# A change to a kernel

A Trainium2 kernel in Tile for eight cores. Each change is traced through the code before it is run; then its result is given, and at the end why.

## The reference

~~~python
import math
import jax, jax.numpy as jnp
from jax import lax
import numpy as np
D_MODEL = 2048
BATCH = 1
SEQ = 256
DEPTH = 1
N_HEADS_A = 16
D_LAT = 256
D_HEAD_A = 128
D_ATTN = N_HEADS_A * D_HEAD_A
N_HEADS_IDX = 16
D_IDX = 64
TOPK_MAX = 256
Q_BLOCK = 128
D_RNN = 2048
N_BLK_RNN = 16
D_BLK_RNN = D_RNN // N_BLK_RNN
CONV_W = 4
LRU_C = 8.0
N_BUCKETS = 32
MAX_DIST = 128
ALPHA = (2 * DEPTH) ** 0.25
BETA = (8 * DEPTH) ** -0.25
LN_EPS = 1e-5
IN_SIZES = (N_HEADS_A * D_LAT, D_LAT, D_ATTN, N_HEADS_IDX * D_IDX, D_IDX, N_HEADS_IDX,
            D_RNN, D_RNN, D_MODEL, D_MODEL)
D_IN = sum(IN_SIZES)
SPLIT_POINTS = tuple(int(v) for v in np.cumsum(IN_SIZES)[:-1])
kernel_name = "hybrid_dsa_rglru_gated_deepnorm"
def _layernorm(x, g, b):
    xf = x.astype(jnp.float32)
    mu = jnp.mean(xf, axis=-1, keepdims=True)
    var = jnp.mean(jnp.square(xf - mu), axis=-1, keepdims=True)
    return ((xf - mu) * lax.rsqrt(var + LN_EPS)).astype(x.dtype) * g + b
def _rmsnorm(x, g):
    xf = x.astype(jnp.float32)
    return (xf * lax.rsqrt(jnp.mean(jnp.square(xf), axis=-1, keepdims=True) + LN_EPS)).astype(x.dtype) * g
def _t5_bucket(dist):
    n = jnp.maximum(dist, 0)
    max_exact = N_BUCKETS // 2
    nf = jnp.maximum(n, 1).astype(jnp.float32)
    large = max_exact + (jnp.log(nf / max_exact) / math.log(MAX_DIST / max_exact)
                         * (N_BUCKETS - max_exact)).astype(jnp.int32)
    large = jnp.minimum(large, N_BUCKETS - 1)
    return jnp.where(n < max_exact, n, large)
def _sparse_attention(q_lat, c_kv, q_idx, k_idx, w_idx, rel_bias, w_uv):
    B, T = q_lat.shape[:2]
    K = min(TOPK_MAX, T // 4)
    nb = T // Q_BLOCK
    key_pos = jnp.arange(T, dtype=jnp.int32)
    idx_scale = (D_IDX ** -0.5) * (N_HEADS_IDX ** -0.5)
    att_scale = D_LAT ** -0.5
    def blockify(a):
        return jnp.moveaxis(a.reshape((B, nb, Q_BLOCK) + a.shape[2:]), 1, 0)
    def one_block(args):
        qb, qib, wb, blk = args
        q_pos = blk * Q_BLOCK + jnp.arange(Q_BLOCK, dtype=jnp.int32)
        s = jax.nn.relu(jnp.einsum('bqhd,bsd->bqhs', qib, k_idx).astype(jnp.float32))
        score = jnp.einsum('bqhs,bqh->bqs', s, wb.astype(jnp.float32)) * idx_scale
        causal = key_pos[None, :] <= q_pos[:, None]
        score = jnp.where(causal[None], score, -jnp.inf)
        _, sel = lax.top_k(score, K)
        c_sel = jax.vmap(lambda c_b, i_b: c_b[i_b])(c_kv, sel)
        logits = jnp.einsum('bqhd,bqkd->bqhk', qb, c_sel).astype(jnp.float32) * att_scale
        dist = q_pos[None, :, None] - sel
        bias = rel_bias[_t5_bucket(dist)]
        logits = logits + jnp.moveaxis(bias, -1, 2).astype(jnp.float32)
        logits = jnp.where((dist >= 0)[:, :, None, :], logits, -jnp.inf)
        p = jax.nn.softmax(logits, axis=-1).astype(c_sel.dtype)
        o = jnp.einsum('bqhk,bqkd->bqhd', p, c_sel)
        o = jnp.einsum('bqhd,hde->bqhe', o, w_uv)
        return o.reshape(B, Q_BLOCK, D_ATTN)
    out = lax.map(one_block, (blockify(q_lat), blockify(q_idx), blockify(w_idx),
                              jnp.arange(nb, dtype=jnp.int32)))
    return jnp.moveaxis(out, 0, 1).reshape(B, T, D_ATTN)
def _rglru(xr, conv_w, conv_b, w_gate_a, b_gate_a, w_gate_x, b_gate_x, lru_lambda):
    B, T, _ = xr.shape
    xp = jnp.pad(xr, ((0, 0), (CONV_W - 1, 0), (0, 0)))
    xc = conv_b + sum(conv_w[k] * xp[:, k:k + T] for k in range(CONV_W))
    xb = xc.reshape(B, T, N_BLK_RNN, D_BLK_RNN)
    r = jax.nn.sigmoid(jnp.einsum('btnd,nde->btne', xb, w_gate_a).reshape(B, T, D_RNN) + b_gate_a)
    i = jax.nn.sigmoid(jnp.einsum('btnd,nde->btne', xb, w_gate_x).reshape(B, T, D_RNN) + b_gate_x)
    log_a = -LRU_C * r.astype(jnp.float32) * jax.nn.softplus(-lru_lambda.astype(jnp.float32))
    a = jnp.exp(log_a)
    mult = jnp.sqrt(-jnp.expm1(2.0 * log_a))
    mult = jnp.where(jnp.arange(T)[None, :, None] == 0, 1.0, mult)
    b = mult * (i * xc).astype(jnp.float32)
    def combine(left, right):
        a1, b1 = left
        a2, b2 = right
        return a1 * a2, a2 * b1 + b2
    _, h = lax.associative_scan(combine, (a, b), axis=1)
    return h.astype(xr.dtype)
def setup_float32(seed: int = 0) -> dict:
    key = jax.random.key(0)
    ks = jax.random.split(key, 18)
    f32 = jnp.float32
    nrm = lambda k, shape, s: jax.random.normal(k, shape, f32) * s
    u = jax.random.uniform(ks[9], (DEPTH, D_RNN), f32, 0.9, 0.999)
    p = u ** (1.0 / LRU_C)
    lru_lambda = jnp.log(p) - jnp.log1p(-p)
    return {
        "x": jax.random.normal(ks[0], (BATCH, SEQ, D_MODEL), f32),
        "w_in": nrm(ks[1], (DEPTH, D_MODEL, D_IN), D_MODEL ** -0.5),
        "kv_norm_g": 1.0 + nrm(ks[2], (DEPTH, D_LAT), 0.02),
        "w_uv": nrm(ks[3], (DEPTH, N_HEADS_A, D_LAT, D_HEAD_A), D_LAT ** -0.5),
        "w_branch_a": nrm(ks[4], (DEPTH, D_ATTN, D_MODEL), BETA * D_ATTN ** -0.5),
        "conv_w": nrm(ks[5], (DEPTH, CONV_W, D_RNN), CONV_W ** -0.5),
        "conv_b": nrm(ks[6], (DEPTH, D_RNN), 0.02),
        "w_gate_a": nrm(ks[7], (DEPTH, N_BLK_RNN, D_BLK_RNN, D_BLK_RNN), D_BLK_RNN ** -0.5),
        "b_gate_a": nrm(ks[8], (DEPTH, D_RNN), 0.02),
        "w_gate_x": nrm(ks[10], (DEPTH, N_BLK_RNN, D_BLK_RNN, D_BLK_RNN), D_BLK_RNN ** -0.5),
        "b_gate_x": nrm(ks[11], (DEPTH, D_RNN), 0.02),
        "lru_lambda": lru_lambda,
        "w_branch_b": nrm(ks[12], (DEPTH, D_RNN, D_MODEL), BETA * D_RNN ** -0.5),
        "rel_bias": nrm(ks[13], (N_BUCKETS, N_HEADS_A), 0.5),
        "w_out": nrm(ks[14], (DEPTH, D_MODEL, D_MODEL), BETA * D_MODEL ** -0.5),
        "ln_g": 1.0 + nrm(ks[15], (DEPTH, D_MODEL), 0.02),
        "ln_b": nrm(ks[16], (DEPTH, D_MODEL), 0.02),
    }
def reference_float32(x, w_in, kv_norm_g, w_uv, w_branch_a, conv_w, conv_b, w_gate_a, b_gate_a,
              w_gate_x, b_gate_x, lru_lambda, w_branch_b, rel_bias, w_out, ln_g, ln_b):
    B, T, _ = x.shape
    for l in range(DEPTH):
        proj = jnp.einsum('btd,dc->btc', x, w_in[l])
        (q_lat, c_kv, attn_gate, q_idx, k_idx, w_idx,
         x_rnn, rnn_gate, g_a, g_b) = jnp.split(proj, SPLIT_POINTS, axis=-1)
        q_lat = q_lat.reshape(B, T, N_HEADS_A, D_LAT)
        c_kv = _rmsnorm(c_kv, kv_norm_g[l])
        q_idx = q_idx.reshape(B, T, N_HEADS_IDX, D_IDX)
        attn = _sparse_attention(q_lat, c_kv, q_idx, k_idx, w_idx, rel_bias, w_uv[l])
        branch_a = jnp.einsum('btc,cd->btd', attn * jax.nn.silu(attn_gate), w_branch_a[l])
        h = _rglru(x_rnn, conv_w[l], conv_b[l], w_gate_a[l], b_gate_a[l],
                   w_gate_x[l], b_gate_x[l], lru_lambda[l])
        branch_b = jnp.einsum('btc,cd->btd', h * jax.nn.silu(rnn_gate), w_branch_b[l])
        merged = jax.nn.sigmoid(g_a) * branch_a + jax.nn.sigmoid(g_b) * branch_b
        sub = jnp.einsum('btd,de->bte', merged, w_out[l])
        x = _layernorm(ALPHA * x + sub, ln_g[l], ln_b[l])
    return x
_drawn_inputs = setup_float32
def setup_float32(seed=0):
    import zlib
    import numpy as np
    out = dict(_drawn_inputs(seed))
    spreads = {}
    factors = {'kv_norm_g': 8.0,
     'conv_b': 59.504,
     'w_gate_a': 32.112,
     'b_gate_a': 64.0,
     'b_gate_x': 64.0,
     'lru_lambda': 29.464,
     'rel_bias': 6.067,
     'ln_g': 7.535,
     'ln_b': 7.967,
     'w_gate_x': 8.0}
    for name, (base, spread) in spreads.items():
        noise = np.random.default_rng([zlib.crc32(name.encode()), seed]).standard_normal(out[name].shape)
        drawn = base * np.exp(spread * noise) if base else spread * noise
        out[name] = __import__('jax').numpy.asarray(drawn.astype(out[name].dtype))
    for name, factor in factors.items():
        out[name] = (out[name] * factor).astype(out[name].dtype)
    return out
def setup_inputs():
    return {k: jnp.asarray(v).astype(jnp.bfloat16) for k, v in setup_float32(0).items()}
def reference(**inputs):
    out = reference_float32(**{k: v.astype(jnp.float32) for k, v in inputs.items()})
    return jax.tree.map(lambda v: v.astype(jnp.bfloat16), out)
~~~

## The kernel

This version passes the check below. Parts that the changes do not touch are left out, as marked.

~~~python
import math
import numpy as np
import ml_dtypes
import concourse.bass as bass
from concourse import mybir
BF = mybir.dt.bfloat16
F32 = mybir.dt.float32
AF = mybir.ActivationFunctionType
OP = mybir.AluOpType
X = mybir.AxisListType.X
EIGHT = ("core_a", "core_b", "hbm")
GROUPS = [list(range(8))]
ALPHA = 2 ** 0.25
EPS = 1e-5
BIG = -1.0e30
TAKEN = -(2.0 ** 127)
Q_LAT, C_KV, A_GATE, Q_IDX, K_IDX, W_IDX, X_RNN, R_GATE, G_A, G_B = (
# ... lines 18 to 38 left out
    large = 16 + (np.log(nf / np.float32(16)) / np.float32(math.log(128 / 16)) * np.float32(16)).astype(np.int32)
    large = np.minimum(large, 31)
    return np.where(n < 16, n, large)
def _tables():
    bf = ml_dtypes.bfloat16
    hot = np.zeros((33, 512), np.float32)
    dist = 255 - np.arange(512)
    b = _bucket(dist)
    for m in range(512):
        if dist[m] >= 0:
            hot[b[m], m] = 16.0
        else:
            hot[32, m] = BIG
    causal = np.zeros((8, 32, 256), np.float32)
    keys = np.arange(256)
    for c in range(8):
        for i in range(32):
            q = (i // 16) * 128 + 16 * c + i % 16
            causal[c, i, keys > q] = BIG
    sel = np.zeros((128, 48), np.float32)
    for p in range(128):
        sel[p, p % 32] = 1.0
    for half in range(2):
        for par in range(2):
            for r in range(4):
                sel[64 + 2 * (4 * half + r) + par, 32 + r * 4 + half * 2 + par] = 1.0
    return hot.astype(bf), causal.reshape(256, 256).astype(bf), sel.astype(bf)
def kernel(tc, ins, outs):
    nc = tc.nc
    hot_np, causal_np, sel_np = _tables()
    hot_d = nc.inline_tensor(hot_np, name="hot_table")
    causal_d = nc.inline_tensor(causal_np, name="causal_table")
    sel_d = nc.inline_tensor(sel_np, name="sel_table")
    toep_d = nc.dram_tensor("toep_scratch", [2, 512], BF)
    pid = nc.sync.partition_id()
    with (
        tc.sbuf_pool(name="sb", bufs=1) as sb,
        tc.psum_pool(name="ptp", bufs=2) as ptp,
        tc.psum_pool(name="pmm", bufs=4) as pmm,
        tc.psum_pool(name="plg", bufs=2) as plg,
    ):
        cT = sb.tile([128, 2, 256], F32, name="cT")
        kw = sb.tile([80, 256], F32, name="kw")
        wq = sb.tile([80, 32], F32, name="wq")
        Q = sb.tile([64, 2, 8, 32], F32, name="Q")
        M = sb.tile([128, 2, 256], BF, name="M")
        H = sb.tile([128, 8, 2, 256], BF, name="H")
        A = [sb.tile([128, 8, 2, 128], BF, name=f"A{i}") for i in range(2)]
        G = [[sb.tile([128, 8, 128], BF, name=f"G{i}{j}") for j in range(2)] for i in range(2)]
        S = [sb.tile([128, 8, 6], F32, name=f"S{i}") for i in range(2)]
        Y = [sb.tile([128, 8, 256], BF, name=f"Y{i}") for i in range(2)]
        shared = [cT, kw, wq, Q, M, H, *A, *G[0], *G[1], *S, *Y]
        with (
            tc.collective(replica_groups=GROUPS, shared_outs=[t[:] for t in shared], sems=14) as cc,
            tc.manual_schedule(),
        ):
            s_e1, s_q, s_m, s_h, *s_rest = cc.sems
            s_a, s_s, s_y, s_g = s_rest[0:2], s_rest[2:4], s_rest[4:6], (s_rest[6:8], s_rest[8:10])
            w = ins["w_in"][0].rearrange("(k p) c -> p k c", p=128)
            xd = ins["x"][0].rearrange("(b p) d -> p b d", p=128)
            queue = []
            def cols(start, n, per=None):
                return w[:, :, bass.ds(pid * (per or n) + start, n)]
            def bulk(name, src, n=256, tag=None, parts=2):
                box = []
                k = 16 // parts
                def part(i):
                    if not box:
                        box.append(sb.tile([128, 16, n], BF, name=name, tag=tag or name))
                    return nc.sync.dma_start(out=box[0][:, i * k:(i + 1) * k, :], in_=src[:, i * k:(i + 1) * k, :])
                queue.extend((part, i) for i in range(parts))
                return box
            def pump(n, inst=None):
                for _ in range(n):
                    if queue:
                        f, i = queue.pop(0)
                        dma = f(i)
                        if inst is not None:
                            tc.add_manual_dep(dma.ins, inst.ins.name, mybir.DependencyInfo(mybir.DependencyClass.Sync, mybir.DependencyReason.DATA), reason="paced load")
            x_sb = [sb.tile([128, 2, 512], BF, name=f"x{c}") for c in range(4)]
# ... lines 119 to 126 stand in the diff
            w_ga = bulk("w_ga", cols(G_A, 256))
            wB = bulk("w_bb", ins["w_branch_b"][0].rearrange("(k p) c -> p k c", p=128), tag="w_xr")
            wA = bulk("w_ba", ins["w_branch_a"][0].rearrange("(k p) c -> p k c", p=128))
            wO = bulk("w_o", ins["w_out"][0].rearrange("(k p) c -> p k c", p=128), tag="w_ql0")
            xs = sb.tile([128, 2, 256], BF, name="xs")
            queue.append((lambda i: nc.sync.dma_start(out=xs[:], in_=xd[:, :, bass.ds(pid * 256, 256)]), 0))
            lngb = sb.tile([128, 2, 256], BF, name="lngb")
            for i, n in enumerate(("ln_g", "ln_b")):
                queue.append((lambda i, n=n: nc.sync.dma_start(out=lngb[:, i], in_=ins[n][0:1, :].to_broadcast([128, 256])), i))
            lam = sb.tile([128, 2], BF, name="lam")
            load_x(0)
            load_x(1)
            pump(2)
            load_x(2)
            pump(1)
            load_x(3)
            pump(1)
            nc.sync.dma_start(out=lam[:], in_=ins["lru_lambda"][0].rearrange("(b p) -> p b", p=128))
            pump(4)
            wga = sb.tile([128, 2, 128], BF, name="wga")
# ... lines 147 to 153 stand in the diff
            pump(1)
            causal = sb.tile([32, 256], BF, name="causal")
            nc.sync.dma_start(out=causal[:], in_=causal_d[bass.ds(pid * 32, 32), :])
            pump(2)
            wuv = sb.tile([128, 2, 2, 128], BF, name="wuv")
            rb = sb.tile([33, 2], BF, name="rb")
            hot = sb.tile([33, 512], BF, name="hot")
            sel = sb.tile([128, 48], BF, name="sel")
            ident = sb.tile([128, 128], BF, name="ident")
            nc.gpsimd.memset(ident[:], 1.0)
            nc.gpsimd.affine_select(out=ident[:], in_=ident[:], pattern=[[-1, 128]], compare_op=OP.is_equal,
                                    fill=0.0, base=0, channel_multiplier=1)
            pr = sb.tile([16, 128], BF, name="pr")
            nc.gpsimd.dma_start(out=pr[0:8], in_=ins["conv_w"][0].rearrange("k (b p) -> (k b) p", p=128))
            for i, n in enumerate(("conv_b", "b_gate_a", "b_gate_x")):
                nc.gpsimd.dma_start(out=pr[8 + 2 * i:10 + 2 * i], in_=ins[n][0].rearrange("(b p) -> b p", p=128))
            for u in range(2):
                nc.gpsimd.dma_start(out=pr[14 + u:15 + u], in_=ins["kv_norm_g"].rearrange("o (m u) -> u o m", u=2)[u])
            nc.gpsimd.memset(rb[:], 1.0)
            nc.gpsimd.dma_start(out=rb[0:32], in_=ins["rel_bias"][:, :])
            nc.gpsimd.dma_start(out=hot[:], in_=hot_d[:, :])
            nc.gpsimd.dma_start(out=sel[:], in_=sel_d[:, :])
            flip = sb.tile([128, 128], BF, name="flip")
            nc.gpsimd.memset(flip[:], 1.0)
            nc.gpsimd.affine_select(out=flip[:], in_=flip[:], pattern=[[1, 128]], compare_op=OP.is_equal,
                                    fill=0.0, base=-127, channel_multiplier=1)
            pw = sb.tile([128, 1], F32, name="pw")
            nc.gpsimd.memset(pw[:], -0.5)
            ones32 = sb.tile([128, 128], F32, name="ones32")
            nc.gpsimd.memset(ones32[:], 1.0)
            xp = sb.tile([128, 2, 260], F32, name="xp")
            nc.gpsimd.memset(xp[:, :, 0:3], 0.0)
            ones16 = sb.tile([128, 1], BF, name="ones16")
            nc.gpsimd.memset(ones16[:], 1.0)
            sel32 = sb.tile([128, 48], F32, name="sel32")
            warm = sb.tile([128, 256], BF, name="warm")
            nc.vector.memset(warm[:], 0.0)
            psd = plg.tile([128, 256], F32, name="lg")
            def spin(n):
                for _ in range(n):
                    nc.tensor.matmul(psd[:], lhsT=warm[:, 0:128], rhs=warm[:], start=True, stop=True)
            spin(12)
            sp4 = sb.tile([128, 2], F32, name="sp4")
            xT = sb.tile([128, 16, 256], BF, name="xT")
            psx = [pmm.tile([128, 256], F32, name="mm") for _ in range(2)]
            def turn_x(c):
                tp = ptp.tile([128, 4, 256], BF, name="tp")
                for kk in range(4):
                    for b in range(2):
                        nc.tensor.transpose(tp[:, kk, b * 128:(b + 1) * 128], x_sb[c][:, b, kk * 128:(kk + 1) * 128], ident[:])
                nc.vector.tensor_copy(xT[:, 4 * c:4 * c + 2, :], tp[:, 0:2])
                nc.scalar.copy(xT[:, 4 * c + 2:4 * c + 4, :], tp[:, 2:4])
            turn_x(0)
            for c in range(4):
                spin((6, 0, 0, 0)[c])
                if c < 3:
                    turn_x(c + 1)
                for j in range(2):
                    for k in range(4 * c, 4 * c + 4):
                        nc.tensor.matmul(psx[j][:], lhsT=w_xr[0][:, k, j * 128:(j + 1) * 128], rhs=xT[:, k, :], start=(k == 0), stop=(k == 15))
            def proj(lhsT, m=128, n=1, n2=0, mid=None):
                ps = pmm.tile([128, 256], F32, name="mm")
                for k in range(16):
                    inst = nc.tensor.matmul(ps[:m], lhsT=lhsT(k), rhs=xT[:, k, :], start=(k == 0), stop=(k == 15))
                    if k == 0:
                        pump(n, inst)
                    if k == 7:
                        pump(n2, inst)
                        if mid:
                            mid()
                return ps
            def half(box, j):
                return lambda k: box[0][:, k, j * 128:(j + 1) * 128]
            for j in range(2):
                nc.scalar.copy(xp[:, j, 3:259], psx[j][:])
            nc.scalar.activation(sp4[:], lam[:], AF.Softplus, scale=-1.0)
            nc.scalar.mul(sp4[:], sp4[:], 4.0)
            nc.scalar.activation(warm[:, 0:1], warm[:, 0:1], AF.Tanh)
            tpp = ptp.tile([128, 16], BF, name="tp")
            nc.tensor.transpose(tpp[:], pr[:], ident[0:16, 0:16])
            prT = sb.tile([128, 16], F32, name="prT")
            nc.vector.tensor_copy(prT[:], tpp[:])
            hb = sb.tile([128, 4], F32, name="hb")
            nc.vector.tensor_scalar(hb[:], prT[:, 10:14], 0.5, None, OP.mult)
            xc = sb.tile([128, 2, 256], F32, name="xc")
            xcb = sb.tile([128, 2, 256], BF, name="xcb")
            for j in range(2):
                nc.vector.tensor_scalar(xc[:, j], xp[:, j, 0:256], prT[:, j:j + 1], prT[:, 8 + j:9 + j], OP.mult, OP.add)
                for k in range(1, 4):
# ... lines 243 to 250 stand in the diff
            def rnn_gate(j):
                for g, (wg, t) in enumerate(((wga, tr), (wgx, tx))):
                    ps = plg.tile([128, 256], F32, name="lg")
                    nc.tensor.matmul(ps[:], lhsT=wg[:, j], rhs=xcb[:, j], start=True, stop=True)
                    nc.scalar.activation(t[:, j], ps[:], AF.Tanh, scale=0.5, bias=hb[:, 2 * g + j:2 * g + j + 1])
                nc.vector.tensor_scalar(tr[:, j], tr[:, j], 1.0, sp4[:, j:j + 1], OP.add, OP.mult)
# ... lines 257 to 277 stand in the diff
            inc = cc.remote_dma_broadcast_einops(kw[:], sh[32:42], remote_sem=s_e1, repeat="R p f -> S (R p) f")
# ... lines 279 to 291 stand in the diff
            inc = 0
# ... lines 293 to 298 stand in the diff
            ms = sb.tile([128, 2], F32, name="ms")
# ... lines 300 to 402 stand in the diff
                    nc.scalar.activation(E[b][:, h], L[b][:, h], AF.Exp, scale=1.0 / 16, bias=mx[b][:, 1, h:h + 1], accum_out=mx[b][:, 2, h:h + 1])
            def probs(b):
                n = 128 * (b + 1)
# ... lines 406 to 411 stand in the diff
                    for s in range(b + 1):
                        nc.tensor.transpose(tp[:, h, s], P[b][:, h, s * 128:(s + 1) * 128], ident[:])
                PT[b] = sb.tile([128, 2, 2, 128], BF, name=f"PT{b}")
                nc.scalar.copy(PT[b][:, :, :b + 1], tp[:, :, :b + 1])
            def values(b):
                po = plg.tile([128, 256], F32, name="lg")
                for h in range(2):
                    for s in range(b + 1):
                        nc.tensor.matmul(po[:, h * 128:(h + 1) * 128], lhsT=cv[:, s, h * 128:(h + 1) * 128], rhs=PT[b][:, h, s], start=(s == 0), stop=(s == b))
                nc.vector.tensor_tensor(ao[b][:], po[:].rearrange("p (h t) -> p h t", h=2), ag[:, :, b * 128:(b + 1) * 128], OP.mult)
                inc = cc.remote_dma_broadcast_einops(A[b][:], ao[b][:], remote_sem=s_a[b], repeat="R p j f -> S p R j f")
                cc.wait_inc(s_a[b], inc, acquire=[A[b][:]])
            t_ga = sb.tile([128, 2, 256], F32, name="t_ga")
            t_gb = sb.tile([128, 2, 256], F32, name="t_gb")
# ... lines 426 to 441 stand in the diff
                for k in range(16):
                    inst = nc.tensor.matmul(ps[:], lhsT=wB[0][:, k, j * 128:(j + 1) * 128], rhs=H[:, k // 2, k % 2], start=(k == 0), stop=(k == 15))
                    if k == 0:
                        pump(4, inst)
                nc.vector.scalar_tensor_tensor(mb[:, j], t_gb[:, j], 1.0, ps[:], OP.add, OP.mult)
            ma = sb.tile([128, 2, 256], F32, name="ma")
            mg = [sb.tile([128, 2, 128], BF, name=f"mg{i}") for i in range(2)]
            xa = sb.tile([128, 2, 256], F32, name="xa")
            for b in range(2):
                tok = slice(b * 128, (b + 1) * 128)
                for j in range(2):
                    ps = pmm.tile([128, 256], F32, name="mm")
                    for k in range(16):
                        nc.tensor.matmul(ps[:, :128], lhsT=wA[0][:, k, j * 128:(j + 1) * 128], rhs=A[b][:, k // 2, k % 2], start=(k == 0), stop=(k == 15))
                    nc.vector.scalar_tensor_tensor(ma[:, j, tok], t_ga[:, j, tok], 1.0, ps[:, :128], OP.add, OP.mult)
                    nc.vector.tensor_tensor(mg[b][:, j], ma[:, j, tok], mb[:, j, tok], OP.add)
                    inc = cc.remote_dma_broadcast_einops(G[b][j][:], mg[b][:, j], remote_sem=s_g[b][j], repeat="R p f -> S p R f")
                    cc.wait_inc(s_g[b][j], inc, acquire=[G[b][j][:]])
            nc.vector.tensor_scalar(xa[:], xs[:], ALPHA, None, OP.mult)
            od = outs[0][0].rearrange("(b p) d -> p b d", p=128)
            yf = [sb.tile([128, 256], F32, name=f"yf{b}") for b in range(2)]
            pso = [pmm.tile([128, 256], F32, name="mm") for _ in range(2)]
            for b in range(2):
                for j in range(2):
                    for r in range(8):
                        nc.tensor.matmul(pso[b][:], lhsT=G[b][j][:, r], rhs=wO[0][:, 2 * r + j], start=(j == 0 and r == 0), stop=(j == 1 and r == 7))
            mv = sb.tile([128, 2, 4], F32, name="mv")
            yn = sb.tile([128, 2, 256], F32, name="yn")
            yo = sb.tile([128, 2, 256], BF, name="yo")
            def stats(b):
                nc.vector.scalar_tensor_tensor(yf[b][:], pso[b][:], 0.25, xa[:, b], OP.mult, OP.add)
                sm = sb.tile([128, 6], F32, name=f"sm{b}")
# ... lines 474 to 489 stand in the diff
~~~

## The check

Each version is built for the chip and then run in the instruction-level simulator with its race detector on. The run must end, and the outputs must be finite and agree with the reference within bounds. A version can fail by a data race, a semaphore race, a deadlock, NaN or inf, wrong values, a read of memory that it has not written, or a refusal by the build. The simulator fills memory that was never written with NaN and refuses most reads of bytes that still belong to an earlier tile. Tile gives a tile its slot at its first write; tiles of one tag take their slots in the order in which the code first writes them, while other ready work may be reordered; a deadlock over slots is found when the kernel is built.

## Change 1, to the kernel above

~~~diff
--- before.py
+++ after.py
@@ -119,8 +119,9 @@
             def load_x(c):
                 nc.sync.dma_start(out=x_sb[c][:], in_=xd[:, :, c * 512:(c + 1) * 512])
             w_xr = bulk("w_xr", cols(X_RNN, 256), parts=4)
-            w_ql = [bulk(f"w_ql{h}", cols(Q_LAT + h * 256, 256, per=512), parts=4 - 2 * h) for h in range(2)]
+            w_ql = [bulk("w_ql0", cols(Q_LAT, 256, per=512), parts=4)]
             w_qi = bulk("w_qi", cols(Q_IDX, 128), 128, parts=1)
+            w_ql.append(bulk("w_ql1", cols(Q_LAT + 256, 256, per=512)))
             w_rg = bulk("w_rg", cols(R_GATE, 256))
             w_ag = bulk("w_ag", cols(A_GATE, 256))
             w_gb = bulk("w_gb", cols(G_B, 256))
@@ -147,7 +148,6 @@
             nc.sync.dma_start(out=wga[:], in_=ins["w_gate_a"][0].rearrange("n d e -> d n e"))
             wgx = sb.tile([128, 2, 128], BF, name="wgx")
             nc.sync.dma_start(out=wgx[:], in_=ins["w_gate_x"][0].rearrange("n d e -> d n e"))
-            pump(2)
             ws = sb.tile([128, 16, 42], BF, name="ws")
             nc.sync.dma_start(out=ws[:, :, 0:32], in_=cols(C_KV, 32))
             nc.sync.dma_start(out=ws[:, :, 32:42], in_=cols(K_IDX, 10))
@@ -243,8 +243,8 @@
                     nc.vector.scalar_tensor_tensor(xc[:, j], xp[:, j, k:k + 256], prT[:, 2 * k + j:2 * k + j + 1], xc[:, j], OP.mult, OP.add)
                 nc.vector.tensor_copy(xcb[:, j], xc[:, j])
             qT = sb.tile([128, 2, 2, 256], BF, name="qT")
-            def q_pass(h, u, **kw_):
-                ps = proj(lambda k: w_ql[h][0][:, k, :].rearrange("p (m u) -> p u m", u=2)[:, u], n=0, **kw_)
+            def q_pass(h, u, n1=0, **kw_):
+                ps = proj(lambda k: w_ql[h][0][:, k, :].rearrange("p (m u) -> p u m", u=2)[:, u], n=n1, **kw_)
                 nc.scalar.copy(qT[:, h, u], ps[:])
             tr = sb.tile([128, 2, 256], F32, name="tr")
             tx = sb.tile([128, 2, 256], F32, name="tx")
@@ -257,21 +257,7 @@
             q_pass(0, 0)
             q_pass(0, 1)
             rnn_gate(0)
-            q_pass(1, 0, mid=lambda: rnn_gate(1))
-            la = sb.tile([128, 2, 256], F32, name="la")
-            u_ = sb.tile([128, 2, 256], F32, name="u_")
-            nc.scalar.activation(la[:], tr[:], AF.Exp, scale=-1.0)
-            nc.scalar.activation(u_[:], tr[:], AF.Tanh, scale=0.5)
-            nc.scalar.activation(u_[:], u_[:], AF.Sqrt)
-            nc.scalar.activation(warm[:, 0:1], warm[:, 0:1], AF.Tanh)
-            nc.vector.scalar_tensor_tensor(tx[:], tx[:], 1.0, xc[:], OP.add, OP.mult)
-            fb = sb.tile([2, 512], BF, name="fb")
-            psb = plg.tile([128, 512], F32, name="lg")
-            nc.tensor.matmul(psb[0:2], lhsT=rb[:], rhs=hot[:], start=True, stop=True)
-            nc.vector.tensor_copy(fb[:], psb[0:2])
-            nc.sync.dma_start(out=toep_d[:, :], in_=fb[:])
-            q_pass(1, 1)
-            ps = proj(lambda k: ws[:, k, :], 42, n=0)
+            ps = proj(lambda k: ws[:, k, :], 42, n=0, mid=lambda: rnn_gate(1))
             sh = sb.tile([42, 256], F32, name="sh")
             nc.vector.tensor_copy(sh[:], ps[:42])
             nc.gpsimd.tensor_copy(sel32[:], sel[:])
@@ -279,13 +265,11 @@
             inc += cc.remote_dma_broadcast_einops(wq[:], sh[32:42], remote_sem=s_e1, rearrange="R p (b S q) -> S (R p) (b q)", sizes=dict(b=2, S=8))
             inc += cc.remote_dma_broadcast_einops(cT[:], sh[0:32], remote_sem=s_e1, repeat="R (p u) f -> S (R p) u f", sizes=dict(u=2))
             cc.wait_inc(s_e1, inc, acquire=[cT[:], kw[:], wq[:]])
-            m1 = sb.tile([128, 2, 256], F32, name="m1")
-            hs = sb.tile([128, 2, 256], F32, name="hs", tag="tr")
-            nc.vector.scalar_tensor_tensor(m1[:], la[:], 1.0, u_[:], OP.add, OP.mult)
-            nc.vector.memset(m1[:, :, 0:1], 1.0)
-            nc.vector.scalar_tensor_tensor(tx[:], tx[:], 0.5, m1[:], OP.mult, OP.mult)
-            for j in range(2):
-                nc.vector.tensor_tensor_scan(hs[:, j], la[:, j], tx[:, j], 0.0, OP.mult, OP.add)
+            la = sb.tile([128, 2, 256], F32, name="la")
+            u_ = sb.tile([128, 2, 256], F32, name="u_")
+            nc.scalar.activation(la[:], tr[:], AF.Exp, scale=-1.0)
+            nc.scalar.activation(u_[:], tr[:], AF.Tanh, scale=0.5)
+            nc.vector.scalar_tensor_tensor(tx[:], tx[:], 1.0, xc[:], OP.add, OP.mult)
             ps = proj(lambda k: w_qi[0][:, k, :], n=0)
             qi = sb.tile([128, 256], F32, name="qi")
             nc.scalar.copy(qi[:], ps[:])
@@ -293,6 +277,13 @@
             for h in range(2):
                 inc += cc.remote_dma_broadcast_einops(Q[:, h], qi[64 * h:64 * h + 64], remote_sem=s_q, rearrange="R p (b S q) -> S p R (b q)", sizes=dict(b=2, S=8))
             cc.wait_inc(s_q, inc, acquire=[Q[:]])
+            fb = sb.tile([2, 512], BF, name="fb")
+            psb = plg.tile([128, 512], F32, name="lg")
+            nc.tensor.matmul(psb[0:2], lhsT=rb[:], rhs=hot[:], start=True, stop=True)
+            nc.vector.tensor_copy(fb[:], psb[0:2])
+            nc.sync.dma_start(out=toep_d[:, :], in_=fb[:])
+            q_pass(1, 0, n2=1)
+            nc.scalar.activation(u_[:], u_[:], AF.Sqrt)
             sq = sb.tile([128, 2, 256], BF, name="sq")
             psq = plg.tile([128, 8], F32, name="lg")
             w4 = sb.tile([128, 4], F32, name="w4")
@@ -300,103 +291,97 @@
             dg = sb.tile([128, 2, 128], F32, name="dg")
             st = sb.tile([128, 4, 256], F32, name="st")
             acc = sb.tile([128, 256], F32, name="acc")
-            def stats_c():
-                nc.scalar.activation(sq[:], cT[:], AF.Square)
-                for r in range(4):
-                    nc.tensor.matmul(psq[32 * r:32 * r + 32, 2:6], lhsT=wq[64:80], rhs=sel32[64:80, 32 + 4 * r:36 + 4 * r], start=True, stop=True)
-                for t in range(2):
-                    for u in range(2):
-                        nc.tensor.matmul(psq[:, t:t + 1], lhsT=sq[:, u, t * 128:(t + 1) * 128], rhs=ones16[:], start=(u == 0), stop=(u == 1))
-                nc.vector.tensor_copy(w4[:], psq[:, 2:6])
-                nc.vector.tensor_scalar(ms[:], psq[:, 0:2], 1.0 / 256, EPS, OP.mult, OP.add)
-                nc.gpsimd.tensor_tensor(ms[:], ms[:], pw[:].to_broadcast([128, 2]), OP.pow)
-            def score(o):
+            nc.vector.tensor_tensor(sq[:], cT[:], cT[:], OP.mult)
+            for r in range(4):
+                nc.tensor.matmul(psq[32 * r:32 * r + 32, 2:6], lhsT=wq[64:80], rhs=sel32[64:80, 32 + 4 * r:36 + 4 * r], start=True, stop=True)
+            for t in range(2):
+                for u in range(2):
+                    nc.tensor.matmul(psq[:, t:t + 1], lhsT=sq[:, u, t * 128:(t + 1) * 128], rhs=ones16[:], start=(u == 0), stop=(u == 1))
+            nc.vector.tensor_copy(w4[:], psq[:, 2:6])
+            nc.vector.tensor_scalar(ms[:], psq[:, 0:2], 1.0 / 256, EPS, OP.mult, OP.add)
+            nc.gpsimd.tensor_tensor(ms[:], ms[:], pw[:].to_broadcast([128, 2]), OP.pow)
+            m1 = sb.tile([128, 2, 256], F32, name="m1")
+            hs = sb.tile([128, 2, 256], F32, name="hs", tag="tr")
+            for o in range(4):
                 hf, par = o // 2, o % 2
                 pss = plg.tile([128, 256], F32, name="lg")
                 nc.tensor.matmul(pss[:], lhsT=Q[:, par, 4 * hf:4 * hf + 4, :].rearrange("d r q -> d (r q)"), rhs=kw[0:64, :], start=True, stop=True)
                 nc.scalar.activation(st[:, o], pss[:], AF.Relu)
                 if o == 0:
                     nc.vector.tensor_scalar(acc[:], st[:, o], w4[:, o:o + 1], None, OP.mult)
+                    nc.vector.scalar_tensor_tensor(m1[:], la[:], 1.0, u_[:], OP.add, OP.mult)
                 else:
                     nc.vector.scalar_tensor_tensor(acc[:], st[:, o], w4[:, o:o + 1], acc[:], OP.mult, OP.add)
+                if o == 1:
+                    for t in range(2):
+                        nc.vector.tensor_scalar(dg[:, t], ident[:], ms[:, t:t + 1], None, OP.mult)
+            nc.scalar.activation(warm[:, 0:1], warm[:, 0:1], AF.Tanh)
+            work = [sb.tile([32, 256], F32, name=f"work{i}") for i in range(2)]
+            m8 = sb.tile([32, 8, 8], F32, name="m8")
+            cn = sb.tile([128, 2, 256], BF, name="cn")
+            rsb = sb.tile([128, 256], F32, name="rsb")
+            for u in range(2):
+                nc.gpsimd.tensor_scalar(cT[:, u], cT[:, u], prT[:, 14 + u:15 + u], None, OP.mult)
+            def fold():
+                rs = plg.tile([128, 256], F32, name="lg")
+                for t in range(2):
+                    nc.tensor.matmul(rs[:, t * 128:(t + 1) * 128], lhsT=ones32[:], rhs=dg[:, t], start=True, stop=True)
+                nc.scalar.copy(rsb[:], rs[:])
+                psc = plg.tile([128, 256], F32, name="lg")
+                nc.tensor.matmul(psc[0:32], lhsT=sel32[:, 0:32], rhs=acc[:], start=True, stop=True)
+                nc.vector.tensor_tensor(work[0][:], psc[0:32], causal[:], OP.add)
+            q_pass(1, 1, n1=1, n2=1, mid=fold)
+            for u in range(2):
+                nc.gpsimd.tensor_tensor(cn[:, u], cT[:, u], rsb[:], OP.mult)
+            def rank(rounds):
+                for r in rounds:
+                    a, b = work[r % 2], work[1 - r % 2]
+                    nc.vector.max(m8[:, r], a[:])
+                    nc.vector.match_replace(b[:], m8[:, r], a[:], TAKEN)
+            rank(range(0, 8))
+            mk = sb.tile([32, 256], BF, name="mk")
+            nc.vector.tensor_scalar(mk[:], work[0][:], TAKEN, BIG, OP.not_equal, OP.mult)
+            inc = cc.remote_dma_broadcast_einops(M[:], mk[:], remote_sem=s_m, repeat="R (b q) f -> S (R q) b f", sizes=dict(b=2))
+            cc.wait_inc(s_m, inc, acquire=[M[:]])
             def silu2(ps, out, t):
                 nc.scalar.activation(t, ps[:], AF.Tanh, scale=0.5)
                 nc.vector.scalar_tensor_tensor(out, t, 1.0, ps[:], OP.add, OP.mult)
-            tg = sb.tile([128, 2, 256], F32, name="tg")
-            rg = sb.tile([128, 2, 256], F32, name="rg")
-            hg = sb.tile([128, 2, 256], BF, name="hg")
-            psr = [proj(half(w_rg, 0), n=0, n2=1)]
-            stats_c()
-            score(0)
-            score(1)
-            psr.append(proj(half(w_rg, 1), n=1, n2=1, mid=lambda: (score(2), score(3))))
-            for t in range(2):
-                nc.vector.tensor_scalar(dg[:, t], ident[:], ms[:, t:t + 1], None, OP.mult)
-            for j in range(2):
-                silu2(psr[j], rg[:, j], tg[:, j])
-            nc.vector.tensor_tensor(hg[:], rg[:], hs[:], OP.mult)
-            inc = cc.remote_dma_broadcast_einops(H[:], hg[:], remote_sem=s_h, repeat="R p j f -> S p R j f")
-            cc.wait_inc(s_h, inc, acquire=[H[:]])
-            work = [sb.tile([32, 256], F32, name=f"work{i}") for i in range(2)]
-            m8 = sb.tile([32, 8, 8], F32, name="m8")
             Tr = sb.tile([128, 2, 256], BF, name="Tr")
             nc.sync.dma_start(out=Tr[:], in_=bass.AP(tensor=toep_d[:, :].tensor, offset=0, ap=[[1, 128], [512, 2], [1, 256]]))
             for h in range(2):
                 nc.sync.dma_start(out=wuv[:, :, h, :], in_=ins["w_uv"][0, h].rearrange("(m u) e -> m u e", u=2))
-            def fold():
-                psc = plg.tile([128, 256], F32, name="lg")
-                nc.tensor.matmul(psc[0:32], lhsT=sel32[:, 0:32], rhs=acc[:], start=True, stop=True)
-                nc.vector.tensor_tensor(work[0][:], psc[0:32], causal[:], OP.add)
+            tg = sb.tile([128, 2, 256], F32, name="tg")
+            rg = sb.tile([128, 2, 256], F32, name="rg")
+            hg = sb.tile([128, 2, 256], BF, name="hg")
             ta = sb.tile([128, 2, 256], F32, name="ta", tag="xp")
             ag = sb.tile([128, 2, 256], F32, name="ag")
             T = sb.tile([128, 2, 256], BF, name="T")
             cv = sb.tile([128, 2, 256], BF, name="cv")
-            cn = sb.tile([128, 2, 256], BF, name="cn")
-            rs = plg.tile([128, 256], F32, name="lg")
-            for t in range(2):
-                nc.tensor.matmul(rs[:, t * 128:(t + 1) * 128], lhsT=ones32[:], rhs=dg[:, t], start=True, stop=True)
-            rsb = sb.tile([128, 256], F32, name="rsb")
-            nc.scalar.copy(rsb[:], rs[:])
-            for u in range(2):
-                nc.gpsimd.tensor_scalar(cT[:, u], cT[:, u], prT[:, 14 + u:15 + u], None, OP.mult)
-                nc.gpsimd.tensor_tensor(cn[:, u], cT[:, u], rsb[:], OP.mult)
-            psa = [proj(half(w_ag, 0), n=1, n2=1, mid=fold)]
-            for r in range(8):
-                a, b = work[r % 2], work[1 - r % 2]
-                nc.vector.max(m8[:, r], a[:])
-                nc.vector.match_replace(b[:], m8[:, r], a[:], TAKEN)
-            mk = sb.tile([32, 256], BF, name="mk")
-            nc.vector.tensor_scalar(mk[:], work[0][:], TAKEN, BIG, OP.not_equal, OP.mult)
-            inc = cc.remote_dma_broadcast_einops(M[:], mk[:], remote_sem=s_m, repeat="R (b q) f -> S (R q) b f", sizes=dict(b=2))
-            cc.wait_inc(s_m, inc, acquire=[M[:]])
-            psb = plg.tile([128, 512], F32, name="lg")
-            nc.tensor.matmul(psb[:], lhsT=flip[:], rhs=Tr[:].rearrange("p h j -> p (h j)"), start=True, stop=True)
-            nc.scalar.copy(T[:].rearrange("p h j -> p (h j)"), psb[:])
-            psa.append(proj(half(w_ag, 1), n=1))
-            for j in range(2):
-                silu2(psa[j], ag[:, j], ta[:, j])
+            L, E, mx, P, PT = {}, {}, {}, {}, {}
+            ao = [sb.tile([128, 2, 128], BF, name=f"ao{i}") for i in range(2)]
+            def bias_tile():
+                psb = plg.tile([128, 512], F32, name="lg")
+                nc.tensor.matmul(psb[:], lhsT=flip[:], rhs=Tr[:].rearrange("p h j -> p (h j)"), start=True, stop=True)
+                nc.scalar.copy(T[:].rearrange("p h j -> p (h j)"), psb[:])
             def fold_values():
                 ps = plg.tile([128, 2, 256], F32, name="lg")
                 for s in range(2):
                     for u in range(2):
                         nc.tensor.matmul(ps[:, s], lhsT=cn[:, u, s * 128:(s + 1) * 128], rhs=wuv[:, u].rearrange("p h e -> p (h e)"), start=(u == 0), stop=(u == 1))
                 nc.scalar.copy(cv[:], ps[:])
-            B = [sb.tile([128, 2, 128 * (b + 1)], F32, name=f"B{b}") for b in range(2)]
-            ao = [sb.tile([128, 2, 128], BF, name=f"ao{i}") for i in range(2)]
-            pl, L, E, mx, P, PT = {}, {}, {}, {}, {}, {}
             def logits(b):
                 n = 128 * (b + 1)
-                pl[b] = plg.tile([128, 2, 256], F32, name="lg")
+                ps = plg.tile([128, 2, 256], F32, name="lg")
                 for h in range(2):
                     for u in range(2):
-                        nc.tensor.matmul(pl[b][:, h, :n], lhsT=qT[:, h, u, b * 128:(b + 1) * 128], rhs=cn[:, u, :n], start=(u == 0), stop=(u == 1))
+                        nc.tensor.matmul(ps[:, h, :n], lhsT=qT[:, h, u, b * 128:(b + 1) * 128], rhs=cn[:, u, :n], start=(u == 0), stop=(u == 1))
+                L[b] = sb.tile([128, 2, n], F32, name=f"L{b}")
+                nc.vector.tensor_tensor(L[b][:], ps[:, :, :n], T[:, :, 128 * (1 - b):256], OP.add)
             def exps(b):
                 n = 128 * (b + 1)
-                L[b] = sb.tile([128, 2, n], F32, name=f"L{b}")
                 E[b] = sb.tile([128, 2, n], F32, name=f"E{b}")
                 mx[b] = sb.tile([128, 4, 2], F32, name=f"mx{b}")
-                nc.vector.tensor_tensor(B[b][:], T[:, :, 128 * (1 - b):256], M[:, b, 0:n].unsqueeze(1).to_broadcast([128, 2, n]), OP.add)
-                nc.vector.tensor_tensor(L[b][:], pl[b][:, :, :n], B[b][:], OP.add)
+                nc.vector.tensor_tensor(L[b][:], L[b][:], M[:, b, 0:n].unsqueeze(1).to_broadcast([128, 2, n]), OP.add)
                 nc.vector.reduce_max(mx[b][:, 0], L[b][:], axis=X)
                 nc.vector.tensor_scalar(mx[b][:, 1], mx[b][:, 0], -1.0 / 16, None, OP.mult)
                 for h in range(2):
@@ -406,6 +391,29 @@
                 P[b] = sb.tile([128, 2, n], BF, name=f"P{b}")
                 nc.vector.reciprocal(mx[b][:, 3], mx[b][:, 2])
                 nc.vector.tensor_tensor(P[b][:], E[b][:], mx[b][:, 3].unsqueeze(2).to_broadcast([128, 2, n]), OP.mult)
+            psr = [proj(half(w_rg, j), n=1, n2=1) for j in range(2)]
+            for j in range(2):
+                nc.scalar.activation(tg[:, j], psr[j][:], AF.Tanh, scale=0.5)
+            bias_tile()
+            psa = [proj(half(w_ag, 0), n=1, mid=fold_values)]
+            logits(0)
+            logits(1)
+            for j in range(2):
+                nc.vector.scalar_tensor_tensor(rg[:, j], tg[:, j], 1.0, psr[j][:], OP.add, OP.mult)
+            nc.vector.scalar_tensor_tensor(tx[:], tx[:], 0.5, m1[:], OP.mult, OP.mult)
+            nc.vector.memset(m1[:, :, 0:1], 1.0)
+            exps(0)
+            exps(1)
+            probs(0)
+            for j in range(2):
+                nc.vector.tensor_tensor_scan(hs[:, j], la[:, j], tx[:, j], 0.0, OP.mult, OP.add)
+            probs(1)
+            nc.gpsimd.tensor_tensor(hg[:], rg[:], hs[:], OP.mult)
+            inc = cc.remote_dma_broadcast_einops(H[:], hg[:], remote_sem=s_h, repeat="R p j f -> S p R j f")
+            cc.wait_inc(s_h, inc, acquire=[H[:]])
+            psa.append(proj(half(w_ag, 1), n=0))
+            for j in range(2):
+                silu2(psa[j], ag[:, j], ta[:, j])
             def turn(b):
                 tp = ptp.tile([128, 2, 2, 128], BF, name="tp")
                 for h in range(2):
@@ -426,16 +434,12 @@
             def gate(box, t, j, **kw_):
                 ps = proj(half(box, j), **kw_)
                 nc.scalar.activation(t[:, j], ps[:], AF.Tanh, scale=0.5)
-            gate(w_gb, t_gb, 0, n=0, mid=lambda: (fold_values(), logits(0), logits(1)))
-            exps(0)
-            exps(1)
-            probs(0)
-            probs(1)
-            gate(w_gb, t_gb, 1, n=1, n2=1)
-            gate(w_ga, t_ga, 0, n=2, mid=lambda: turn(0))
-            values(0)
+            gate(w_gb, t_gb, 0, n=1, n2=1)
+            turn(0)
+            gate(w_gb, t_gb, 1, n=1, n2=1, mid=lambda: values(0))
             turn(1)
-            gate(w_ga, t_ga, 1, n=2, mid=lambda: values(1))
+            gate(w_ga, t_ga, 0, n=2, mid=lambda: values(1))
+            gate(w_ga, t_ga, 1, n=3)
             mb = sb.tile([128, 2, 256], F32, name="mb")
             for j in range(2):
                 ps = pmm.tile([128, 256], F32, name="mm")
@@ -474,16 +478,19 @@
                 nc.vector.bn_stats(sm[:], yf[b][:])
                 inc = cc.remote_dma_broadcast_einops(S[b][:], sm[:], remote_sem=s_s[b], repeat="R p f -> S p R f")
                 cc.wait_inc(s_s[b], inc, acquire=[S[b][:]])
-            def norm(b):
+            def rstd(b):
                 nc.vector.bn_aggr(mv[:, b, 0:2], S[b][:])
                 nc.vector.tensor_scalar(mv[:, b, 3:4], mv[:, b, 1:2], EPS, None, OP.add)
                 nc.gpsimd.tensor_tensor(mv[:, b, 2:3], mv[:, b, 3:4], pw[:], OP.pow)
                 nc.vector.scalar_tensor_tensor(yn[:, b], yf[b][:], mv[:, b, 0:1], lngb[:, 0], OP.subtract, OP.mult)
+            def norm(b):
                 nc.vector.scalar_tensor_tensor(yo[:, b], yn[:, b], mv[:, b, 2:3], lngb[:, 1], OP.mult, OP.add)
                 inc = cc.remote_dma_broadcast_einops(Y[b][:], yo[:, b], remote_sem=s_y[b], repeat="R p f -> S p R f")
                 cc.wait_inc(s_y[b], inc, acquire=[Y[b][:]])
                 nc.sync.dma_start(out=od[:, b], in_=Y[b][:].rearrange("p r f -> p (r f)"))
             stats(0)
+            rstd(0)
+            stats(1)
             norm(0)
-            stats(1)
+            rstd(1)
             norm(1)
~~~

### Trace

1. The diff in order.
- Loads: `w_ql0`, then `w_qi`, then `w_ql1`; one `pump(2)` is dropped.
- `q_pass` gains `n1`.
- The middle block: `ws` projection moves before `q_pass(1, ...)`, carrying `rnn_gate(1)` as `mid`; `la`, `u_`, `tx` move behind the first exchange; the `m1`, memset, `tx`, scan block leaves its place; `fb`/`toep_d` and the Sqrt move.
- Scores: `stats_c` and `score` are inlined; `m1` is computed in the score loop; `dg`, `cT`, `rsb`, `cn`, `fold` and `rank` move.
- Attention: `L` is now `ps + T`, then `+ M`; `B` is gone; `psr`, `psa`, `logits`, `exps`, `probs` interleave with the recurrence; `hg` goes to gpsimd.
- Gates: pump counts and `mid`s change. Tail: `norm` is split into `rstd` and `norm`.

2. Does every weight arrive before its reader? The queue holds w_xr 4, w_ql0 4, w_qi 1, w_ql1 2, w_rg 2, w_ag 2, w_gb 2, w_ga 2, wB 2, wA 2, wO 2, xs 1, lngb 2, which is 28. The early pumps 2+1+1+4+1+2 = 11 reach through w_ql1. `q_pass(1, 0, n2=1)` issues 1 and `q_pass(1, 1, n1=1, n2=1)` issues 2: w_rg both, w_ag first. The two `psr` projections issue 4: w_ag second, w_gb both, w_ga first. `psa[0]` issues w_ga second. The gates issue 2, 2, 2, 3: wB, wA, wO, then xs and lngb. The sum is 11+3+4+1+9 = 28. Each box exists when its lambda runs; the later `pump(4, inst)` finds an empty queue.

3. Do the shared tags bite? wB takes the slot of `w_xr`, whose last reader is the `psx` matmuls; wO takes that of `w_ql0`, whose last reader is `q_pass(0, 1)`. Both precede in code. `hs` takes the slot of `tr`; the last readers of `tr` are the Exp and Tanh into `la` and `u_`, and the first write to `hs` is the scan, far later. `ta` takes `xp`, last read by the convolution. No cycle here.

4. PSUM slots. `pmm` has 4: psr0, psr1, psa0, psa1, then the first `w_gb` gate wants the slot of psr0. Its last reader is `nc.vector.scalar_tensor_tensor(rg[:, j], tg[:, j], 1.0, psr[j][:], ...)`, which stands before that gate and needs only `tg`. It closes. `plg` has 2: bias, `fold_values`, logits 0, logits 1. Each is evacuated by a copy or the add into `L[b]` placed right behind it; logits 1 waits for the `cv` copy, which waits only on PE. `fold` uses `rs` then `psc` within one `mid`, each with its reader following. It closes.

5. First writes of moved data. `rsb` is written in `fold`, which runs inside `q_pass(1, 1)`, before the gpsimd multiply into `cn`. `dg` is written at o == 1, before `fold`. `sq` reads `cT` before the gpsimd scaling in code order. `sel32` is copied ahead of the `psq` matmuls. `wuv` and `Tr` are loaded before `fold_values` and `bias_tile`. `toep_d` is written by the `fb` DMA ahead of the `Tr` read; how that DRAM pair is ordered is not printed. The gpsimd multiply into `hg` has only SBUF operands, which suits the engine's lack of PSUM access.

6. Ranking: r = 0 reads work[0] and writes work[1]; r = 3 reads work[1] and writes work[0]; r = 7 reads work[1] and writes work[0]. `mk` reads work[0], with 64 entries taken. Correct.

7. Logits: the old sum was `ps + (T + M)`, the new is `(ps + T) + M`. Masked entries stay near -1e30, and kept ones have M of zero, so the values agree to rounding. Correct.

8. The recurrence. The old order was m1 = (la + 1) * u_, then `nc.vector.memset(m1[:, :, 0:1], 1.0)`, then tx = tx * 0.5 * m1. The new order prints `nc.vector.scalar_tensor_tensor(tx[:], tx[:], 0.5, m1[:], OP.mult, OP.mult)` and only afterwards the memset of `m1`. Is there another reader of `m1` after the memset? None is printed: the scan reads `la` and `tx`. So the memset has no effect, and position 0 of `tx` carries (1 + a) * sqrt(tanh) in place of 1. The dependency tracking keeps exactly this program order, since the memset writes what the multiply reads; it is not a race.

9. How large is the difference? The reference has `mult = jnp.where(jnp.arange(T)[None, :, None] == 0, 1.0, mult)`. The setup scales `lru_lambda` by 29.464. The smallest unscaled value is for u = 0.9: p = 0.9^(1/8) = 0.98692, log(p/(1-p)) = 4.32, scaled about 127. Softplus(-127) is near 1e-55, below the smallest fp32 number, so `sp4` is 0. Then tr = 0, la = exp(0) = 1, u_ = tanh(0) = 0, and m1 = 2 * 0 = 0 for every position. In the reference a = 1, mult is 0 for t ≥ 1 and 1 for t = 0, so h at every t equals i * xc of token 0.

10. In the changed kernel tx is 0 at t = 0 as at t = 1, 128 and 255; the scan with la = 1 and start 0.0 gives hs = 0 at all 256 positions. `hg` is then 0, `H` is 0 on all cores, and the `wB` product is 0. The whole recurrent branch vanishes. In the reference conv_b has spread about 0.02 * 59.5 = 1.2 and i is of order one half, so h is of order one half to one. After the gate, `w_branch_b`, half from the sigmoid and `w_out`, the missing part of `sub` is of order 0.1 beside a normalised stream of about 1.2, then multiplied by ln_g near 7.5: an error around half a unit on most outputs. All stays finite.

11. Tail: `rstd(0)` reads `S[0]` after `stats(0)` and its wait; `stats(1)` uses its own `sm1`, `S[1]` and `s_s[1]`; `norm(b)` reads `yn` and `mv[:, b, 2:3]` written in `rstd(b)`. Nothing is lost.

12. Weighing: loads, slots, exchanges and the attention order close on the printed lines. The late memset is certain on every schedule and removes the branch wholly for these inputs. The forecast is finite outputs that miss the reference.

Verdict before the run: it gives wrong values (chance of passing: 4 in 100).

### Result

The version gave wrong values.

~~~text
AssertionError: relative error 7.270714e-02 > 2e-2
assert 0.07270714100864804 < 0.02
~~~

## Trying a fix

Step 8 of the trace names the fault: `nc.vector.memset(m1[:, :, 0:1], 1.0)` stands behind the multiply of `tx` by `m1`, its only later reader. Steps 9 and 10 carry it to a lost recurrent branch, which fits the message's relative error of 7.270714e-02 against the bound of 2e-2.

~~~diff
--- before.py
+++ after.py
@@ -401,6 +401,6 @@
             for j in range(2):
                 nc.vector.scalar_tensor_tensor(rg[:, j], tg[:, j], 1.0, psr[j][:], OP.add, OP.mult)
+            nc.vector.memset(m1[:, :, 0:1], 1.0)
             nc.vector.scalar_tensor_tensor(tx[:], tx[:], 0.5, m1[:], OP.mult, OP.mult)
-            nc.vector.memset(m1[:, :, 0:1], 1.0)
             exps(0)
             exps(1)
~~~

With the memset ahead of the multiply, `tx` at position 0 becomes 0.5 * (tanh + 1) * xc, which is i * xc, and the scan carries it onward as the reference does. Both instructions stay on the Vector engine, and no tile, slot or count changes. The run already ended without a race or a refusal, so the remaining risk is a second numerical slip that the missing branch hid, such as in the moved attention sums. Chance of passing: 95 in 100.

The patched version passed the check.

The pass confirms that the order of the memset and the multiply was the fault, and that no second numerical slip large enough to fail the check lay behind it for these inputs; the patched version was not run on a chip. The patch cures the fault: position 0 again carries the 1 that the reference asks for. It swaps two lines on one engine and gives up no part of the change. No other printed place shows the same slip.

## Why change 1 failed

The deciding rule comes from the code: an overwrite of one element must precede the read that it is meant for. Before the change the memset of `m1` stood between the product that fills `m1` and the multiply that consumes it, in one block, and that order protected the lines.

The trace in hindsight. Step 8 decided it, and steps 9 and 10 showed that nothing of the branch survives. Recounted: 11+3+4+1+9 = 28 loads; the logit at u = 0.9 is 4.32, times 29.464 about 127. Step 10's estimate of half a unit, on outputs scaled by `ln_g` near 7.5, is about 0.067 relative, close to what was reported. Step 5 left the `toep_d` ordering open; the patched version keeps that pair and passed, which fits an ordered pair but does not show by what rule. The failed comparison alone did not separate the parts closed in steps 2 to 7 and 11. The pass of the patched version, which leaves them untouched, bears them out under the check.

To carry over. When a block that patches one element of a buffer before using it is split and moved, check that the patch still precedes the read, and work out with the test's inputs how much of the result rests on that element.
